# A change to a kernel

A Trainium2 kernel in raw Bass. Each change is traced through the code before it is run; then its result is given, and at the end why.

## The inputs

From the reference program:

~~~python
D_MODEL = 1024
BATCH = 1
SEQ = 256
DEPTH = 1
MEM_LEN = 256
MOBA_HEADS = D_MODEL // 128
MOBA_HEAD_DIM = 64
MOBA_WIDTH = MOBA_HEADS * MOBA_HEAD_DIM
MOBA_BLOCK = 256
MOBA_TOPK = 3
MOBA_Q_CHUNK = 32
GLA_HEADS = 4
GLA_VAL_DIM = (D_MODEL // 2) // GLA_HEADS
GLA_KEY_DIM = GLA_VAL_DIM // 2
GLA_K_WIDTH = GLA_HEADS * GLA_KEY_DIM
GLA_V_WIDTH = GLA_HEADS * GLA_VAL_DIM
GLA_GATE_RANK = 16
GLA_GATE_TEMP = 16.0
GLA_CHUNK = 64
MIX_WIDTH = MOBA_WIDTH + GLA_V_WIDTH
IN_SPLITS = (MOBA_WIDTH, MOBA_WIDTH, MOBA_WIDTH, GLA_K_WIDTH, GLA_K_WIDTH, GLA_V_WIDTH, GLA_V_WIDTH, GLA_GATE_RANK)
IN_WIDTH = 3 * MOBA_WIDTH + 2 * GLA_K_WIDTH + 2 * GLA_V_WIDTH + GLA_GATE_RANK
XATTN_HEADS = 4
XATTN_HEAD_DIM = D_MODEL // XATTN_HEADS
D_FF = 4 * D_MODEL
LN_EPS = 1e-5
RMS_EPS = 1e-6
DEEPNORM_ALPHA = (2.0 * DEPTH) ** 0.25
DEEPNORM_BETA = (8.0 * DEPTH) ** -0.25
kernel_name = "hymba_moba_gla_deepnorm_layer"
_drawn_inputs = setup_inputs
def setup_inputs(seed: int = 0) -> dict:
    key = jax.random.key(seed)
    ks = jax.random.split(key, 32)
    f32 = jnp.float32
    def nrm(k, shape, fan_in, gain=1.0):
        return jax.random.normal(k, shape, f32) * (gain * fan_in ** -0.5)
    L = DEPTH
    b = DEEPNORM_BETA
    in_gains = (1.0, 1.0, b, 1.0, 1.0, b, 1.0, 1.0)
    pieces = [nrm(ks[10 + i], (L, D_MODEL, w), D_MODEL, g) for i, (w, g) in enumerate(zip(IN_SPLITS, in_gains))]
    w_in = jnp.concatenate(pieces, axis=-1)
    xkv = jnp.concatenate([nrm(ks[20], (L, D_MODEL, D_MODEL), D_MODEL), nrm(ks[21], (L, D_MODEL, D_MODEL), D_MODEL, b)], axis=-1)
    return {
        "x": jax.random.normal(ks[0], (BATCH, SEQ, D_MODEL), f32),
        "mem": jax.random.normal(ks[1], (BATCH, MEM_LEN, D_MODEL), f32),
        "w_in": w_in,
        "w_gate_up": nrm(ks[2], (L, GLA_GATE_RANK, GLA_K_WIDTH), GLA_GATE_RANK),
        "b_gate": 0.1 * jax.random.normal(ks[3], (L, GLA_K_WIDTH), f32),
        "gla_norm_g": 1.0 + 0.02 * jax.random.normal(ks[4], (L, GLA_VAL_DIM), f32),
        "w_mix_o": nrm(ks[5], (L, MIX_WIDTH, D_MODEL), MIX_WIDTH, b),
        "ln1_g": 1.0 + 0.02 * jax.random.normal(ks[6], (L, D_MODEL), f32),
        "ln1_b": 0.02 * jax.random.normal(ks[7], (L, D_MODEL), f32),
        "w_xq": nrm(ks[8], (L, D_MODEL, D_MODEL), D_MODEL),
        "w_xkv": xkv,
        "w_xo": nrm(ks[9], (L, D_MODEL, D_MODEL), D_MODEL, b),
        "ln2_g": 1.0 + 0.02 * jax.random.normal(ks[22], (L, D_MODEL), f32),
        "ln2_b": 0.02 * jax.random.normal(ks[23], (L, D_MODEL), f32),
        "w_ff1": nrm(ks[24], (L, D_MODEL, D_FF), D_MODEL, b),
        "w_ff2": nrm(ks[25], (L, D_FF, D_MODEL), D_FF, b),
        "ln3_g": 1.0 + 0.02 * jax.random.normal(ks[26], (L, D_MODEL), f32),
        "ln3_b": 0.02 * jax.random.normal(ks[27], (L, D_MODEL), f32),
    }
def setup_inputs(seed=0):
    import zlib
    import numpy as np
    out = dict(_drawn_inputs(seed))
    spreads = {}
    factors = {'w_gate_up': 2.839,
     'b_gate': 7.089,
     'gla_norm_g': 25.296,
     'ln1_g': 2.716,
     'ln1_b': 2.861,
     'ln2_g': 7.664,
     'ln2_b': 7.863,
     'ln3_g': 7.821,
     'ln3_b': 8.73}
    for name, (base, spread) in spreads.items():
        noise = np.random.default_rng([zlib.crc32(name.encode()), seed]).standard_normal(out[name].shape)
        drawn = base * np.exp(spread * noise) if base else spread * noise
        out[name] = __import__('jax').numpy.asarray(drawn.astype(out[name].dtype))
    for name, factor in factors.items():
        out[name] = (out[name] * factor).astype(out[name].dtype)
    return out
~~~

## The kernel

This version passes the check below. Parts that the changes do not touch are left out, as marked.

~~~python
from contextlib import ExitStack
import numpy as np
import concourse.bass as bass
from concourse import mybir
D = 1024
S = 256
P = 128
HA, DA = 8, 64
HG, DK, DV = 4, 64, 128
CHUNK = 64
RANK = 16
HX, DX = 4, 256
F = 4 * D
GATE_TEMP = 16.0
LN_EPS, RMS_EPS = 1e-5, 1e-6
ALPHA = 2.0 ** 0.25
QA, KA, VA, QG, KG, VG, RG, GL = 0, 512, 1024, 1536, 1792, 2048, 2560, 3072
LEVELS = [64, 32, 16, 8, 4, 2, 1]
SLOPES = [2.0 ** (-8.0 * (h + 1) / HA) for h in range(HA)]
MASKED = -1e36
C_ID, C_DIST, C_MASK = 0, P, P + 3 * P
N_CONST = C_MASK + len(LEVELS) * P
WARM_UP = [512, 512, 128]
G = 8
def shape_constants():
    c = np.zeros((P, N_CONST), np.float32)
    c[:, C_ID:C_ID + P] = np.eye(P)
    q, k = np.arange(P)[:, None], np.arange(S)[None, :]
    c[:, C_DIST:C_DIST + P] = np.where(k[:, :P] <= q, k[:, :P] - q, MASKED)
    c[:, C_DIST + P:C_DIST + 3 * P] = np.where(k <= q + P, k - q - P, MASKED)
    s, t = np.arange(P)[:, None], np.arange(P)[None, :]
    for n, w in enumerate(LEVELS):
# ... lines 33 to 35 left out
CHUNKS = [
    ("w_in", "cols", QG), ("w_in", "cols", QA), ("w_in", "cols", KA), ("w_in", "cols", VA),
    ("w_in", "cols", VG), ("w_in", "cols", RG),
    ("w_xkv", "cols", 0), ("w_xkv", "cols", 512), ("w_xkv", "cols", 1024),
    ("w_mix_o", "rows", 0), ("w_mix_o", "rows", 512),
    ("w_xkv", "cols", 1536),
    ("w_xq", "cols", 0), ("w_xq", "cols", 512),
# ... lines 43 to 70 left out
FRONT_FILLS = (
    [("qg0", 0), ("qg1", 1), ("kg0", 2), ("kg1", 3), ("glr", 4), ("qa0", 5), ("qa1", 6), ("qa2", 7), ("qa3", 4), ("z", 0),
     ("ka0", 1), ("ka1", 2), ("ka2", 3), ("ka3", 0), ("va0", 2)]
    + [(f"score{h}", b) for h, b in enumerate((4, 5, 6, 7, 1, 3, 0, 2))] + [("va1", 4), ("vg0", 5), ("vg1", 1)]
# ... lines 75 to 87 left out
FILL = {}
for _name, _bank in FRONT_FILLS:
    FILL[_name] = (_bank, sum(b == _bank for b, _ in FILL.values()))
# ... lines 91 to 93 left out
FF_BASE = [sum(b == bank for b, _ in FILL.values()) for bank in range(8)]
def build(nc, x, lead, memT, w_in, w_glr, w_gate_up, b_gate, gla_norm_g, w_mix_o, ln1_g, ln1_b, w_xq, w_xkv,
# ... lines 96 to 101 left out
    with ctx:
        def sb(name, shape, dt=f32):
            return ctx.enter_context(nc.sbuf_tensor(name, shape, dt))
        def sem(name):
            return ctx.enter_context(nc.semaphore(name))
        raw = sb("raw", [P, RAW, 2048])
        w_hi = sb("w_hi", [P, 2, 2, 2048], f32r)
        w_lo = sb("w_lo", [P, 2, 2, 2048], f32r)
        actA = sb("actA", [P, 2, 8, S], f32r)
        actA_hi, actA_lo = actA[:, 0], actA[:, 1]
        actB = sb("actB", [P, 2, 8, S], f32r)
        actB_hi, actB_lo = actB[:, 0], actB[:, 1]
        X = sb("X", [P, 2, D])
        wglr = sb("wglr", [P, 8, RANK])
        wgu = sb("wgu", [6 * RANK, 256])
        wgu_split = sb("wgu_split", [6 * RANK, 256], f32r)
        glrT = sb("glrT", [6 * RANK, S], f32r)
        bgate = sb("bgate", [P, 2])
        headsel = sb("headsel", [P, 2])
        gnorm = sb("gnorm", [P, DV])
        negmax = sb("negmax", [P, 2 * HA])
        sums = sb("sums", [P, 2 * HA])
        rsums = sb("rsums", [P, 2 * HA])
        diag = sb("diag", [P, 8])
        ssq = sb("ssq", [P, 8])
# ... lines 127 to 133 stand in the diff
        cmax = sb("cmax", [P, 2 * HX])
        cneg = sb("cneg", [P, 2 * HX])
        csum = sb("csum", [P, 2 * HX])
        crec = sb("crec", [P, 2 * HX])
        with ExitStack() as first:
            const = first.enter_context(nc.sbuf_tensor("const", [P, N_CONST], f32))
            probs = first.enter_context(nc.sbuf_tensor("probs", [P, HA * 384], f32))
            probsT = first.enter_context(nc.sbuf_tensor("probsT", [P, HA * 384], f32))
            qk = first.enter_context(nc.sbuf_tensor("qk", [P, 2048], f32))
            values = first.enter_context(nc.sbuf_tensor("values", [P, 2048], f32))
# ... lines 144 to 147 left out
        again = sb("again", [P, N_CONST + 2 * HA * 384 + 2048 + 2048 + 2560 + 1536 + 512 + 512], f32r)
        at = dict(const=0, probs=N_CONST)
        at["probsT"] = at["probs"] + HA * 384
        at["qk"] = at["probsT"] + HA * 384
        at["values"] = at["qk"] + 2048
        at["gla"] = at["values"] + 2048
        at["att"] = at["gla"] + 2560
        at["reset"] = at["att"] + 1536
        at["qkdiag"] = at["reset"] + 512
        def shared(name, a, b):
            return again[:, at[name] + a:at[name] + b]
# ... lines 159 to 176 left out
        lnb = probsT[:, 2048:3072]
# ... lines 178 to 196 left out
        bank = [ctx.enter_context(nc.psum_tensor(f"bank{b}", [P, 512], f32)) for b in range(8)]
        bank_full = [sem(f"bank_full{b}") for b in range(8)]
        bank_free = [sem(f"bank_free{b}") for b in range(8)]
        raw_in = [sem(f"raw_in{r}") for r in range(RAW)]
        hi_done = sem("hi_done")
        lo_done = sem("lo_done")
        early_in = [sem(f"early_in{n}") for n in range(len(EARLY_LOADS))]
        wglr_zeroed, wglr_hi, wglr_lo = map(sem, ("wglr_zeroed", "wglr_hi", "wglr_lo"))
        wgu_hi, wgu_lo, glr_hi = map(sem, ("wgu_hi", "wgu_lo", "glr_hi"))
        early_hi, early_lo, first_x_hi = sem("early_hi"), sem("early_lo"), sem("first_x_hi")
        pool_lo = sem("pool_lo")
        rows_used = sem("rows_used")
        wglr_in, wgu_in, const_in, masks_in = map(sem, ("wglr_in", "wgu_in", "const_in", "masks_in"))
# ... lines 210 to 215 stand in the diff
        lev_q_zeroed = sem("lev_q_zeroed")
        bias_done, score_done, exp_done, prob_done = map(sem, ("bias_done", "score_done", "exp_done", "prob_done"))
        mix_hi = sem("mix_hi")
        right_done = sem("right_done")
        cright_done, cq_lo_done = sem("cright_done"), sem("cq_lo_done")
        expr_done, gate_done = sem("expr_done"), sem("gate_done")
        expo_done, decay_done, lev_done, qkdiag_done = map(sem, ("expo_done", "decay_done", "lev_done", "qkdiag_done"))
        ssq_done, meansq_done, rms_done, glao_done = map(sem, ("ssq_done", "meansq_done", "rms_done", "glao_done"))
        var_done, rstd_done, ln_done = map(sem, ("var_done", "rstd_done", "ln_done"))
        seeded = sem("seeded")
        yT_lo = sem("yT_lo")
        xT_hi = sem("xT_hi")
        cneg_done, cexp_done, cprob_done = map(sem, ("cneg_done", "cexp_done", "cprob_done"))
        mem_hi, mem_lo, mem_sum = sem("mem_hi"), sem("mem_lo"), sem("mem_sum")
        cq_hi_done, cT_hi_done = sem("cq_hi_done"), sem("cT_hi_done")
        cross_hi = sem("cross_hi")
        small_done, sq_done, hid_hi, hid_lo = map(sem, ("small_done", "sq_done", "hid_hi", "hid_lo"))
# ... lines 233 to 236 left out
        def freed(name):
            return bank_free[FILL[name][0]]
        def wait_out(eng, name):
            b, before = FILL[name]
            eng.wait_ge(bank_free[b], before + 1)
# ... lines 242 to 255 left out
        block_order = list(block_home)
# ... lines 257 to 266 left out
        def _(sp):
            def chunk_source(c, half):
                name, kind, at = CHUNKS[c]
                w = weights[name]
                if kind == "cols":
                    return w[half * 512:(half + 1) * 512, at:at + 512].rearrange("(a p) n -> p a n", p=P)
                return w[at + half * 256:at + (half + 1) * 256, :].rearrange("(a p) n -> p a n", p=P)
            def load(u, src, tiles):
                if u >= RAW:
                    wait_lo(sp, u - RAW)
                sp.dma_start(half_view(u).rearrange("p (a n) -> p a n", a=tiles), src).then_inc(raw_in[u % RAW], 16)
            def load_chunk(c):
                for half in range(2):
                    load(unit(c, half), chunk_source(c, half), 4 if CHUNKS[c][1] == "cols" else 2)
            def load_ln(n):
                g, b = ln_rows[n]
                sp.dma_start(lng, g.partition_broadcast(P)).then_inc(ln_in[n], 16)
                sp.dma_start(lnb, b.partition_broadcast(P)).then_inc(ln_in[n], 16)
            for n, (k0, k1) in enumerate(EARLY_LOADS):
                sp.dma_start(early_raw[:, k0:k1, :].rearrange("p k n -> p (k n)"),
                             lead[:, k0 * EARLY_ROW:k1 * EARLY_ROW]).then_inc(early_in[n], 16)
                if n == WGLR_BEHIND:
                    sp.dma_start(wglr[:].rearrange("p a n -> p (a n)"), w_glr).then_inc(wglr_in, 16)
            load_chunk(1)
            load_chunk(2)
            sp.dma_start(const[:, 0:C_MASK], consts[:, 0:C_MASK]).then_inc(const_in, 16)
            for c in range(3, 6):
                load_chunk(c)
            sp.dma_start(const[:, C_MASK:N_CONST], consts[:, C_MASK:N_CONST]).then_inc(masks_in, 16)
            load(MEM_UNIT, memT.rearrange("(a p) s -> p a s", p=P), 8)
            load_chunk(6)
            sp.dma_start(X[:], x.rearrange("(t p) n -> p t n", p=P)).then_inc(x_in, 16)
# ... lines 299 to 302 left out
            sp.wait_ge(bank_full[FILL["pv1"][0]], FILL["pv1"][1] + 1)
# ... lines 304 to 307 left out
            def load_ff1(u, g):
                sp.dma_start(raw[:, u % RAW, :].rearrange("p (a n) -> p a n", a=4),
                             ff1_src[u % 2][:, :, bass.ds(g * 512, 512)]).then_inc(raw_in[u % RAW], 16)
            def load_ff2(u, g):
                sp.dma_start(raw[:, u % RAW, :].rearrange("p (a n) -> p a n", a=2),
                             w_ff2[bass.ds(g * 512 + (u % 2) * 256, 256), :].rearrange("(a p) n -> p a n", p=P))\
                    .then_inc(raw_in[u % RAW], 16)
            for c, source, g in ((C_FF1_0, load_ff1, 0), (C_FF1_1, load_ff1, 1), (C_FF2_0, load_ff2, 0)):
                for half in range(2):
                    u = unit(c, half)
                    wait_lo(sp, u - RAW)
                    source(u, g)
                if c == C_FF1_0:
                    sp.wait_ge(ln_done, 4)
                    load_ln(1)
            u0 = unit(C_LOOP, 0)
            with sp.Fori(0, G // 2 - 1) as i:
                for n in range(4):
                    for half in range(2):
                        k = 2 * n + half
                        sp.wait_ge(lo_done, i * 8 + lo_count(u0 + k - RAW))
                        if n % 2 == 0:
                            load_ff1(u0 + k, i * 2 + 2 + n // 2)
                        else:
                            load_ff2(u0 + k, i * 2 + 1 + n // 2)
            for half in range(2):
                u = unit(C_LAST, half)
                wait_lo(sp, u - RAW)
# ... lines 336 to 346 stand in the diff
            pool.memset(reset[:], 1.0).then_inc(pool_link, 1)
            pool.memset(minus_half[:], -0.5).then_inc(half_done, 1)
            pool.wait_ge(pool_link, 1)
            pool.memset(reset[:, :].rearrange("p (c s) -> p c s", s=CHUNK)[:, :, 0:1], 0.0).then_inc(reset_done, 1)
            pool.memset(headsel[:], 0.0).then_inc(pool_link, 1)
            pool.wait_ge(pool_link, 2)
            pool.memset(headsel[0:64, 0:1], 1.0).then_inc(headsel_done, 1)
# ... lines 354 to 358 left out
            for h in range(HA):
                pool.tensor_scalar(probsT[:, h * 384:(h + 1) * 384], const[:, C_DIST:C_DIST + 384],
                                   SLOPES[h] * DA ** 0.5, None, ALU.mult).then_inc(bias_done, 1)
            for name in ("qg0", "qg1", "kg0", "kg1"):
                wait_out(pool, name)
            pool.tensor_tensor(qkdiag[:], qgT, kgT, ALU.mult).then_inc(qkdiag_done, 1)
# ... lines 365 to 370 left out
            for n in range(len(LEVELS) + 1):
                w = LEVELS[n] if n < len(LEVELS) else P
                def part(v, c):
# ... lines 374 to 382 left out
                pool.tensor_tensor(part(lev[n % 2], 0), part(kgT, 0), part(expo[n % 2], 0), ALU.mult).then_inc(lev_done, 1)
                if n == len(LEVELS):
                    pool.tensor_tensor(part(lev[n % 2], 1), part(qgT, 1), part(expo[n % 2], 1), ALU.mult)\
                        .then_inc(lev_done, 1)
                else:
                    for r in range(2):
                        own = slice(64 * r, 64 * r + 64)
# ... lines 390 to 392 left out
                        pool.tensor_tensor(lev_q[n % 2][own, :, r, :].rearrange("p a (b w) -> p a b w", w=w), q, e,
                                           ALU.mult).then_inc(lev_done, 1)
            pool.wait_ge(small_in, 32)
            for t in range(2):
                wait_out(pool, f"rg{t}")
                v = sg[:, t, :].rearrange("p (h n) -> p h n", h=HG)
                pool.tensor_tensor(v, v, gnorm[:, :].unsqueeze(1).to_broadcast([P, HG, DV]), ALU.mult)\
                    .then_inc(gate_done, 1)
            def lo_half(u, half):
                cut = slice(half * 1024, (half + 1) * 1024)
                pool.wait_ge(hi_done, hi_count(u))
                pool.tensor_tensor(w_lo[:, 0, 1, cut], half_view(u)[:, cut], w_hi[:, 0, 1, cut].bitcast(f32),
# ... lines 405 to 410 left out
            for n in range(3):
                if n == 1:
                    pool.wait_ge(ln_done, 4)
# ... lines 414 to 416 left out
                for t in range(2):
                    pool.wait_ge(var_done, 2 * n + t + 1)
                    pool.tensor_tensor(rstd[:, n, t, :], vareps[:, n, t, :], minus_half[:, 0:1], ALU.pow)\
                        .then_inc(rstd_done, 1)
                    if n == 1 and t == 0:
                        lo_half(unit(C_FF1_0, 1), 1)
                    if n == 1 and t == 0:
                        wait_out(pool, "yt01")
                        pool.wait_ge(xT_hi, 6)
# ... lines 426 to 431 stand in the diff
                act.wait_ge(raw_in[u % RAW], raw_count(u))
                if chunk is not None and chunk >= 2:
                    before = chunk - 2
                    if before in ROWS_END:
                        act.wait_ge(rows_used, ROWS_END[before])
                    elif before in CHUNK_END:
                        wait_full(act, CHUNK_END[before])
                    else:
                        act.wait_ge(bank_full[3], FF_BASE[3] + 1)
                act.copy(dst, half_view(u)).then_inc(hi_done, 1)
            def hi_half(c, half):
                hi(unit(c, half), w_hi[:, c % 2, half, :], c)
            def evacuate(name, dst, scale=None):
                b = wait_full(act, name)
                if scale is None:
                    return act.copy(dst, b[:, :]).then_inc(freed(name), 1)
                return act.mul(dst, b[:, :], scale).then_inc(freed(name), 1)
            def right(name):
                b = wait_full(act, name)
                dst, scale = block_home[name]
                if scale is None:
                    act.copy(dst, b[:, S:2 * S]).then_inc(right_done, 1)
                else:
                    act.mul(dst, b[:, S:2 * S], scale).then_inc(right_done, 1)
            act.wait_ge(half_done, 1)
            act.copy(diag[:], minus_half[:])
            for n, k0, k1, a, b in EARLY_CUTS[1:]:
                act.wait_ge(early_in[n], 16)
                act.copy(early_part(actA_hi, w_hi, k0, k1, a, b), early_raw[:, k0:k1, a:b]).then_inc(early_hi, 1)
# ... lines 461 to 480 left out
            act.activation(zabs, zabs, ACT.Exp, scale=-1.0).then_inc(act_link, 1)
# ... lines 482 to 489 left out
            def exps(h):
                for t, (a, b) in enumerate(((0, P), (P, 3 * P))):
# ... lines 492 to 496 left out
                    act.activation(v, v, ACT.Exp, bias=negmax[:, 2 * h + t:2 * h + t + 1], scale=-1.0,
# ... lines 498 to 521 left out
            def exp_r(t):
                b = wait_full(act, f"rg{t}")
                act.activation(sg[:, t, :], b[:, :], ACT.Exp, scale=-1.0).then_inc(expr_done, 1)
# ... lines 525 to 540 left out
            def seed(bank_at, t, c):
                act.mul(bank_at[:, :], X[:, t, c * 512:(c + 1) * 512], ALPHA).then_inc(seeded, 1)
            def decay(n):
                act.wait_ge(expo_done, n + 1)
                act.activation(expo[n % 2], expo[n % 2], ACT.Exp, scale=1.0 / GATE_TEMP).then_inc(decay_done, 1)
# ... lines 546 to 658 left out
            def seed_cross(t):
                act.wait_ge(ln_done, 2 * t + 2)
# ... lines 661 to 684 left out
            def hid(g2, f, n):
                act.wait_ge(sq_done, n)
                act.copy(actB_hi[:, 4 * g2 + 2 * f:4 * g2 + 2 * f + 2, :],
                         relu[:, f, :].rearrange("p (m s) -> p m s", m=2)).then_inc(hid_hi, 1)
            def hi_loop(k, half, i):
# ... lines 690 to 693 left out
                else:
                    act.wait_ge(bank_full[3], i * 2 + (FF_BASE[3] + 1 + k // 2))
                act.copy(w_hi[:, (C_LOOP + k) % 2, half, :], raw[:, u % RAW, :]).then_inc(hi_done, 1)
# ... lines 697 to 716 left out
            for t in range(2):
                act.wait_ge(ln_done, 4 + 2 * t + 2)
                for c in range(2):
                    b = 4 + 2 * t + c
                    act.wait_ge(bank_free[b], FF_BASE[b])
                    seed(bank[b], t, c)
            small_terms(0, [n + 1 for n in FF_BASE])
            hid(1, 0, 3)
            small_terms(1, [n + 1 for n in FF_BASE])
# ... lines 726 to 728 left out
            with act.Fori(0, G // 2 - 1) as i:
                for g in range(2):
                    n = 4 + 2 * g
                    hi_loop(2 * g + 1, 0, i)
                    hi_loop(2 * g + 1, 1, i)
                    act.wait_ge(hid_lo, i * 4 + (n - 3))
                    small_terms(0, [i * 2 + (n + 2 + g) for n in FF_BASE])
                    hid(g, 0, i * 4 + (n + 1))
                    act.wait_ge(hid_lo, i * 4 + (n - 2))
                    small_terms(1, [i * 2 + (n + 2 + g) for n in FF_BASE])
# ... lines 739 to 744 stand in the diff
            def link(ins):
                chain[0] += 1
                ins.then_inc(dve_link, 1)
                dve.wait_ge(dve_link, chain[0])
            def lo(u, dst, hi_part):
                dve.wait_ge(hi_done, hi_count(u))
                dve.tensor_tensor(dst, half_view(u), hi_part.bitcast(f32), ALU.subtract).then_inc(lo_done, 1)
            def lo_half(c, half):
                lo(unit(c, half), w_lo[:, c % 2, half, :], w_hi[:, c % 2, half, :])
# ... lines 754 to 756 left out
            for n, (load, k0, k1, a, b) in enumerate(EARLY_CUTS):
# ... lines 758 to 761 left out
                dve.tensor_tensor(early_part(actA_lo, w_lo, k0, k1, a, b), early_raw[:, k0:k1, a:b],
                                  early_part(actA_hi, w_hi, k0, k1, a, b).bitcast(f32), ALU.subtract).then_inc(early_lo, 1)
# ... lines 764 to 767 left out
            def left(name):
                b = wait_full(dve, name)
                dve.wait_ge(right_done, block_order.index(name) + 1)
                dst, scale = block_home[name]
                if scale is None:
                    dve.tensor_tensor(dst, b[:, 0:S], dst, ALU.add).then_inc(freed(name), 1)
                else:
                    dve.scalar_tensor_tensor(dst, b[:, 0:S], scale, dst, ALU.mult, ALU.add).then_inc(freed(name), 1)
            low_rows = slice(2 * RANK, 4 * RANK)
# ... lines 777 to 783 left out
            low_rows = slice(4 * RANK, 6 * RANK)
# ... lines 785 to 793 left out
            for f in range(2):
                i = dve.tensor_scalar(zlin[:, f * S:(f + 1) * S], b[:, f * S:(f + 1) * S], bgate[:, f:f + 1], None, ALU.add)
                i.then_inc(freed("z") if f == 1 else dve_link, 1)
            chain[0] += 1
            dve.wait_ge(dve_link, chain[0])
            wait_out(dve, "z")
            dve.scalar_tensor_tensor(zabs, zlin, -1.0, zlin, ALU.mult, ALU.max).then_inc(zabs_done, 1)
            lo_half(2, 1)
            dve.wait_ge(softplus_done, 1)
            link(dve.scalar_tensor_tensor(zlin, zlin, 0.0, zabs, ALU.min, ALU.subtract))
            dve.wait_ge(reset_done, 1)
            dve.tensor_tensor_scan(cum, reset[:], zlin, 0.0, ALU.mult, ALU.add).then_inc(cum_done, 1)
# ... lines 806 to 811 left out
            def score(h):
                b = wait_full(dve, f"score{h}")
                dve.wait_ge(bias_done, h + 1)
                for t, (a, e) in enumerate(((0, P), (P, 3 * P))):
                    i = dve.tensor_tensor_reduce(
                        out=probs[:, h * 384 + a:h * 384 + e], in0=b[:, a:e],
                        in1=probsT[:, h * 384 + a:h * 384 + e], scale=-DA ** -0.5, scalar=3e38,
                        op0=ALU.add, op1=ALU.min, accum_out=negmax[:, 2 * h + t:2 * h + t + 1])
                    i.then_inc(score_done if t == 0 else freed(f"score{h}"), 1)
            def norm(h):
                dve.wait_ge(exp_done, 2 * h + 2)
                link(dve.reciprocal(rsums[:, 2 * h:2 * h + 2], sums[:, 2 * h:2 * h + 2]))
                for t, (a, e) in enumerate(((0, P), (P, 3 * P))):
                    v = probs[:, h * 384 + a:h * 384 + e]
                    dve.tensor_scalar(v, v, rsums[:, 2 * h + t:2 * h + t + 1], None, ALU.mult).then_inc(prob_done, 1)
# ... lines 827 to 840 left out
            def exponents(n):
# ... lines 842 to 856 left out
                def last(c):
# ... lines 858 to 863 left out
                else:
# ... lines 865 to 868 left out
                    dve.tensor_tensor(ev[:, :, 3, :], cv[:, :, 3, :], last(2), ALU.add).then_inc(expo_done, 1)
# ... lines 870 to 882 left out
            def silu(t):
# ... lines 884 to 888 left out
                dve.tensor_tensor(v, v, b[:, :], ALU.mult).then_inc(freed(f"rg{t}"), 1)
# ... lines 890 to 925 left out
            def memk_sum(h):
                wait_out(dve, f"xk{h}1")
                parts = [(0, 1), (1, 2)] if h == 0 else [(0, 2)]
                for a, b in parts:
                    v = memk_halves[h][:, a:b]
                    i = dve.tensor_tensor(memkT[:, 2 * h + a:2 * h + b, :], v[:, :, 0, :], v[:, :, 1, :], ALU.add)
                    if b < 2:
                        link(i)
# ... lines 934 to 941 left out
            for t in range(2):
                b = bank[FILL[f"av{t}"][0]]
                for h in range(HG):
                    v = vg[:, t, h * DV:(h + 1) * DV]
                    k = 4 * t + 2 * (h // 2) + h % 2
                    i = dve.scalar_tensor_tensor(v, v, diag[:, k:k + 1], b[:, h * DV:(h + 1) * DV], ALU.mult, ALU.add)
                    i.then_inc(dve_link if h < HG - 1 else freed(f"av{t}"), 1)
                chain[0] += HG - 1
            for t in range(2):
                dve.wait_ge(ssq_done, 4 * t + 4)
                dve.wait_ge(dve_link, chain[0])
                dve.tensor_scalar(meansq[:, 4 * t:4 * t + 4], ssq[:, 4 * t:4 * t + 4], 1.0 / DV, RMS_EPS,
                                  ALU.mult, ALU.add).then_inc(meansq_done, 1)
            for t in range(2):
                dve.wait_ge(rms_done, t + 1)
                dve.wait_ge(gate_done, t + 1)
                for h in range(HG):
                    v = vg[:, t, h * DV:(h + 1) * DV]
                    dve.scalar_tensor_tensor(v, v, rms[:, 4 * t + h:4 * t + h + 1], sg[:, t, h * DV:(h + 1) * DV],
                                             ALU.mult, ALU.mult).then_inc(glao_done, 1)
# ... lines 962 to 964 left out
            lo_half(10, 1)
            lo_half(11, 0)
            lo_half(11, 1)
            def half_stats(n, t, c, banks):
                b, full, _ = banks[c]
                dve.wait_ge(full[0], full[1])
                dve.bn_stats(stats[:, n, t, c, :], b[:, :]).then_inc(dve_link, 1)
# ... lines 972 to 993 stand in the diff
                         (bank_full[FILL[f"{name}{t}{c}"][0]], FILL[f"{name}{t}{c}"][1] + 1),
                         freed(f"{name}{t}{c}")) for c in range(2)]
            def xpose(n, name):
                t, c = divmod(n % 4, 2)
                b = wait_full(dve, name)
                dve.wait_ge(xT_hi, n + 1)
                sl = (slice(None), slice(4 * c, 4 * c + 4), slice(t * P, (t + 1) * P))
# ... lines 1001 to 1015 left out
            def cq_left(h, m):
# ... lines 1017 to 1019 left out
                dve.tensor_tensor(v, b[:, 0:S], v, ALU.add).then_inc(freed(f"xq{h}{m}"), 1)
            def cq(h):
                sl = (slice(None), slice(2 * h, 2 * h + 2), slice(None))
# ... lines 1023 to 1039 left out
            def cmaxes(h):
                b = wait_full(dve, f"cs{h}")
                link(dve.tensor_reduce(cmax[:, 2 * h:2 * h + 2], b[:, :].rearrange("p (t m) -> p t m", t=2),
                                       AX.X, ALU.max))
                dve.tensor_scalar(cneg[:, 2 * h:2 * h + 2], cmax[:, 2 * h:2 * h + 2], -DX ** -0.5, None, ALU.mult)\
                    .then_inc(cneg_done, 1)
            def cnorm(h):
                dve.wait_ge(cexp_done, h + 1)
                wait_out(dve, f"cs{h}")
                link(dve.reciprocal(crec[:, 2 * h:2 * h + 2], csum[:, 2 * h:2 * h + 2]))
                for t in range(2):
                    v = cprobs[:, h, t, :]
                    dve.tensor_scalar(v, v, crec[:, 2 * h + t:2 * h + t + 1], None, ALU.mult).then_inc(cprob_done, 1)
# ... lines 1053 to 1094 left out
            def square(f, small, free):
                for m in range(2):
                    v = relu[:, f, m * S:(m + 1) * S]
                    dve.wait_ge(small_done, small + (2 * f + m + 1))
                    dve.tensor_tensor(v, bank[2 * f + m][:, 0:S], v, ALU.add).then_inc(bank_free[2 * f + m], 1)
                for m in range(2):
                    dve.wait_ge(bank_free[2 * f + m], free[2 * f + m])
# ... lines 1102 to 1114 left out
            def first_square(t):
                wait_out(dve, f"hid{t}")
                dve.tensor_tensor(relu[:, t, :], relu[:, t, :], relu[:, t, :], ALU.mult).then_inc(sq_done, 1)
# ... lines 1118 to 1159 left out
        def _(pe):
            def begin(name):
                b, before = FILL[name]
                if before:
                    pe.wait_ge(bank_free[b], before)
                return bank[b]
            def full(name):
                return bank_full[FILL[name][0]]
            def three(dst, stat, mov, start, stop, on=False):
                pe.matmul(dst, stat[0], mov[0], start=start, stop=False, skip_group_check=on)
                pe.matmul(dst, stat[0], mov[1], start=False, stop=False, skip_group_check=on)
                return pe.matmul(dst, stat[1], mov[0], start=False, stop=stop, skip_group_check=on)
# ... lines 1172 to 1177 left out
            A, B = (actA_hi, actA_lo), (actB_hi, actB_lo)
            def features(c, step, src, name, ready=None, between=None):
# ... lines 1180 to 1190 left out
                i.then_inc(full(name), 1)
            def tokens(c, t, src, name, between={}):
# ... lines 1193 to 1199 left out
                i.then_inc(full(name), 1)
            def rows(c, part, src, names, base, seeds, between={}):
                for t in range(2):
                    for n in range(2):
# ... lines 1204 to 1213 left out
                        if part == 1:
                            i.then_inc(full(names[2 * t + n]), 1)
# ... lines 1216 to 1229 left out
            banks = [begin(name) for name in first_names]
            b = begin("glr")
            def low_rank(a):
# ... lines 1233 to 1237 left out
                if a == 4:
                    i.then_inc(full("glr"), 1)
# ... lines 1240 to 1249 left out
            for k in range(8):
# ... lines 1251 to 1258 left out
                for m in range(4):
                    i = low(0, banks[m], k, m)
                    if k == 7:
                        i.then_inc(full(first_names[m]), 1)
            qa = [f"qa{m}" for m in range(4)]
            banks = []
            def queries(half):
# ... lines 1266 to 1272 left out
                for k in range(4 * half, 4 * half + 4):
                    for m in range(4):
                        i = low(1, banks[m], k, m)
                        if k == 7:
                            i.then_inc(full(qa[m]), 1)
# ... lines 1278 to 1283 left out
            i.then_inc(full("z"), 1)
            queries(1)
            for m in range(4):
# ... lines 1287 to 1295 left out
                i.then_inc(full(f"ka{m}"), 1)
            def score(h):
# ... lines 1298 to 1300 left out
                pe.matmul(b[:, P:3 * P], qaT[r, h // 2, P:S], kaT[r, h // 2, :], start=True, stop=True)\
                    .then_inc(full(f"score{h}"), 1)
            def transpose_probs(h):
# ... lines 1304 to 1307 left out
                i.then_inc(full(f"pt{h}"), 1)
# ... lines 1309 to 1329 left out
            i.then_inc(full("diag"), 1)
# ... lines 1331 to 1333 left out
            for n in range(2):
# ... lines 1335 to 1342 left out
                i.then_inc(full(f"pv{n}"), 1)
            def level(n):
# ... lines 1345 to 1350 left out
                i.then_inc(full(f"lv{n}"), 1)
            wait_lo(pe, MEM_UNIT)
            def off():
                pe.wait_ge(lev_done, 3 * len(LEVELS) + 2)
                banks = [begin("off0"), begin("off1")]
                for f in range(2):
                    for r in range(2):
                        v = lev[1][64 * r:64 * r + 64, f * S:(f + 1) * S]
                        i = pe.matmul(banks[r][:, f * P:(f + 1) * P], v[:, 0:P], v[:, P:S], start=True, stop=True)
                        if f == 1:
                            i.then_inc(full(f"off{r}"), 1)
            def memory_keys(h, m):
                c, at = 6 + h // 2, 2 * (h % 2) + m
# ... lines 1364 to 1372 left out
                i.then_inc(full(f"xk{h}{m}"), 1)
# ... lines 1374 to 1392 left out
            for t in range(2):
# ... lines 1394 to 1399 left out
                i.then_inc(full(f"av{t}"), 1)
# ... lines 1401 to 1403 left out
            def transpose_gla():
                for t in range(2):
# ... lines 1406 to 1409 left out
                    i.then_inc(full(f"gt{t}"), 1)
# ... lines 1411 to 1414 left out
            def transpose_x(n, t, name, halves=(0, 1)):
                for c in halves:
                    b = begin(f"{name}{t}{c}")
                    pe.wait_ge(ln_done, 4 * n + 2 * t + c + 1)
                    for m in range(4):
                        i = turn(b[:, m * P:(m + 1) * P], X[:, t, (4 * c + m) * P:(4 * c + m + 1) * P], m == 0)
                    i.then_inc(full(f"{name}{t}{c}"), 1)
# ... lines 1422 to 1426 left out
            def cscore(h):
# ... lines 1428 to 1437 left out
                i.then_inc(full(f"cs{h}"), 1)
            def ctranspose(h):
# ... lines 1440 to 1444 left out
                i.then_inc(full(f"cpt{h}"), 1)
            def cvalues(h):
                b = begin(f"cpv{h}")
                wait_out(pe, f"cpt{h}")
                for d in range(2):
                    for m in range(2):
                        k, at = 4 + 2 * (h // 2) + m, h % 2 * DX + d * P
# ... lines 1452 to 1454 left out
                i.then_inc(full(f"cpv{h}"), 1)
            def normed(name):
                return lambda c: [wait_out(pe, f"{name}{t}{c}") for t in range(2)]
            def block(c, m, name, ready=None):
# ... lines 1459 to 1469 left out
                i.then_inc(full(name), 1)
# ... lines 1471 to 1494 left out
            rows(14, 0, B, xo, 0, 4, between={
# ... lines 1496 to 1499 left out
            rows(15, 1, B, xo, 4, 4, between={(3, 2): lambda: transpose_x(1, 0, "yt", [0]), (3, 3): lambda: transpose_x(1, 0, "yt", [1])})
# ... lines 1501 to 1504 left out
            def transpose_hidden():
                for t in range(2):
# ... lines 1507 to 1510 left out
                    i.then_inc(full(f"ht{t}"), 1)
            def ff1(par, lo_need, free_need, between=None):
                for m in range(4):
                    pe.wait_ge(bank_free[m], free_need[m])
                    for k in range(8):
# ... lines 1516 to 1518 left out
                        pe.matmul(bank[m][:, :].rearrange("p (h s) -> p h s", h=2), w_hi[:, par, k // 4, a:a + P],
# ... lines 1520 to 1522 left out
                for m in range(4):
                    for k in range(8):
                        a = (k % 4) * 512 + m * P
                        i = pe.matmul(bank[m][:, S:2 * S], w_lo[:, par, k // 4, a:a + P], actA_hi[:, k, :],
                                      start=False, stop=k == 7, skip_group_check=True)
                    i.then_inc(bank_full[m], 1)
            def ff2(g2, par, lo_need, hid_need=None, first=False, last=False):
                if not first:
                    pe.wait_ge(hid_lo, hid_need)
                for t in range(2):
                    for n in range(2):
# ... lines 1534 to 1545 stand in the diff
                    i.then_inc(rows_used, 1)
            def need(c):
                return [lo_count(unit(c, half)) for half in range(2)]
            ff1(C_FF1_1 % 2, need(C_FF1_1), FF_BASE, between=transpose_hidden)
            ff2(0, C_FF2_0 % 2, need(C_FF2_0), first=True)
            with pe.Fori(0, G // 2 - 1) as i:
                for g in range(2):
                    c = C_LOOP + 2 * g
                    ff1(c % 2, [i * 8 + n for n in need(c)], [i * 2 + (n + 1 + g) for n in FF_BASE])
                    ff2(1 - g, (c + 1) % 2, [i * 8 + n for n in need(c + 1)], i * 4 + (2 + 2 * g))
            ff2(1, C_LAST % 2, need(C_LAST), 2 * G - 2, last=True)
# ... lines 1557 to 1576 left out
~~~

## The check

Each version is built for the chip and then run in the instruction-level simulator with its race detector on. The run must end, and the outputs must be finite and agree with the reference within bounds. A version can fail by a data race, a semaphore race, a deadlock, NaN or inf, wrong values, a read of memory that it has not written, or a refusal by the build. The simulator fills memory that was never written with NaN and refuses most reads of bytes that still belong to an earlier tile.

## Change 1, to the kernel above

~~~diff
--- before.py
+++ after.py
@@ -127,7 +127,7 @@
         meansq = sb("meansq", [P, 8])
         rms = sb("rms", [P, 8])
         minus_half = sb("minus_half", [P, 8])
-        stats = sb("stats", [P, 3, 2, 2, 6])
+        stats = sb("stats", [P, 3, 2, 3, 6])
         mv = sb("mv", [P, 3, 2, 2])
         vareps = sb("vareps", [P, 3, 2, 1])
         rstd = sb("rstd", [P, 3, 2, 1])
@@ -210,6 +210,8 @@
         small_in, x_in = sem("small_in"), sem("x_in")
         ln_in = [sem(f"ln_in{n}") for n in range(3)]
         out_done = sem("out_done")
+        quarter_full = sem("quarter_full")
+        left_done = sem("left_done")
         dve_link, act_link, pool_link = sem("dve_link"), sem("act_link"), sem("pool_link")
         zabs_done, softplus_done, cum_done = map(sem, ("zabs_done", "softplus_done", "cum_done"))
         reset_done, att_zeroed, headsel_done, half_done = map(sem, ("reset_done", "att_zeroed", "headsel_done", "half_done"))
@@ -336,11 +338,10 @@
                 load_ff2(u, G - 1)
             sp.wait_ge(ln_done, 8)
             load_ln(2)
-            for t in range(2):
-                for n in range(2):
-                    sp.wait_ge(ln_done, 8 + 2 * t + n + 1)
-                    cols = slice(n * 512, (n + 1) * 512)
-                    sp.dma_start(out[t * P:(t + 1) * P, cols], X[:, t, cols]).then_inc(out_done, 16)
+            for n, (t, c) in enumerate([(0, 0), (0, 1), (1, 1)]):
+                sp.wait_ge(ln_done, 8 + n + 1)
+                cols = slice(c * 512, (c + 1) * 512)
+                sp.dma_start(out[t * P:(t + 1) * P, cols], X[:, t, cols]).then_inc(out_done, 16)
             sp.wait_ge(out_done, 64)
         @block.gpsimd
         def _(pool):
@@ -426,6 +427,11 @@
                         sl = (slice(None), slice(4, 8), slice(0, P))
                         pool.tensor_tensor(actA_lo[sl], yT_half, actA_hi[sl].bitcast(f32), ALU.subtract)\
                             .then_inc(yT_lo, 1)
+            pool.wait_ge(ln_in[2], 32)
+            pool.wait_ge(rstd_done, 6)
+            pool.wait_ge(bank_free[6], FF_BASE[6] + 1)
+            pool.scalar_tensor_tensor(X[:, 1, 0:512], X[:, 1, 0:512], rstd[:, 2, 1, :], lnb[:, 0:512], ALU.mult, ALU.add)\
+                .then_inc(left_done, 1)
         @block.scalar
         def _(act):
             def hi(u, dst, chunk=None):
@@ -739,6 +745,8 @@
                     hi_loop(2 * g + 2, 0, i)
                     hid(g, 1, i * 4 + (n + 2))
                     hi_loop(2 * g + 2, 1, i)
+            act.wait_ge(left_done, 1)
+            act.dma_start(out[P:2 * P, 0:512], X[:, 1, 0:512]).then_inc(out_done, 16)
         @block.vector
         def _(dve):
             chain = [0]
@@ -972,22 +980,31 @@
                 chain[0] += 1
             def normalize(n, t, banks):
                 dve.wait_ge(dve_link, chain[0])
-                link(dve.bn_aggr(mv[:, n, t, :], stats[:, n, t, :, :].rearrange("p c k -> p (c k)")))
+                groups = 3 if n == 2 and t == 1 else 2
+                link(dve.bn_aggr(mv[:, n, t, :], stats[:, n, t, 0:groups, :].rearrange("p c k -> p (c k)")))
                 dve.tensor_scalar(vareps[:, n, t, :], mv[:, n, t, 1:2], LN_EPS, None, ALU.add).then_inc(var_done, 1)
                 dve.wait_ge(ln_in[n], 32)
                 cols = [slice(c * 512, (c + 1) * 512) for c in range(2)]
-                kept = [X[:, t, c] if n == 0 else b[:, :] for c, (b, _, _) in zip(cols, banks)]
+                last = n == 2 and t == 1
+                kept = [X[:, t, c] if n == 0 or last and c.start == 0 else b[:, :] for c, (b, _, _) in zip(cols, banks)]
                 for v, c, (b, _, free) in zip(kept, cols, banks):
                     dve.scalar_tensor_tensor(v, b[:, :], mv[:, n, t, 0:1], lng[:, c],
                                              ALU.subtract, ALU.mult).then_inc(free, 1)
                 dve.wait_ge(rstd_done, 2 * n + t + 1)
-                for v, c, (_, full, free) in zip(kept, cols, banks):
+                for v, c, (_, full, free) in list(zip(kept, cols, banks))[1 if last else 0:]:
                     dve.wait_ge(free, full[1])
                     dve.scalar_tensor_tensor(X[:, t, c], v, rstd[:, n, t, :], lnb[:, c],
                                              ALU.mult, ALU.add).then_inc(ln_done, 1)
             def layer_norm(n, t, banks):
-                for c in range(2):
+                for c in range(1 if n == 2 and t == 1 else 2):
                     half_stats(n, t, c, banks)
+                if n == 2 and t == 1:
+                    b, full, _ = banks[1]
+                    dve.wait_ge(quarter_full, 1)
+                    dve.bn_stats(stats[:, n, t, 1, :], b[:, 0:256]).then_inc(dve_link, 1)
+                    dve.wait_ge(full[0], full[1])
+                    dve.bn_stats(stats[:, n, t, 2, :], b[:, 256:512]).then_inc(dve_link, 1)
+                    chain[0] += 2
                 normalize(n, t, banks)
             def front_banks(t, name):
                 return [(bank[FILL[f"{name}{t}{c}"][0]],
@@ -1534,12 +1551,22 @@
                         b = bank[4 + 2 * t + n]
                         if first:
                             pe.wait_ge(seeded, 8 + 2 * t + n + 1)
-                        for k in range(4):
+                        end = last and t == 1 and n == 1
+                        for k in range(2 if end else 4):
                             if t == 0 and n == 0 and k % 2 == 0:
                                 pe.wait_ge(lo_done, lo_need[k // 2])
                             i = three(b[:, :], [a[:, 4 * g2 + k, t * P:(t + 1) * P] for a in B],
                                       [w[:, par, k // 2, (k % 2) * 1024 + n * 512:(k % 2) * 1024 + (n + 1) * 512]
                                        for w in (w_hi, w_lo)], False, last and k == 3, on=True)
+                        for part in range(2 if end else 0):
+                            for k in range(2, 4):
+                                at = (k % 2) * 1024 + n * 512 + part * 256
+                                i = three(b[:, part * 256:(part + 1) * 256],
+                                          [a[:, 4 * g2 + k, t * P:(t + 1) * P] for a in B],
+                                          [w[:, par, 1, at:at + 256] for w in (w_hi, w_lo)],
+                                          False, part == 1 and k == 3, on=True)
+                            if part == 0:
+                                i.then_inc(quarter_full, 1)
                         if last:
                             i.then_inc(bank_full[4 + 2 * t + n], 1)
                 if not last:
~~~

### Trace

1. Hunks in order.
- `stats` grows from `[P, 3, 2, 2, 6]` to `[P, 3, 2, 3, 6]`.
- New semaphores `quarter_full` and `left_done`.
- SP stores three output quarters, for (t, c) = (0,0), (0,1), (1,1).
- Pool gains a final `scalar_tensor_tensor` on `X[:, 1, 0:512]`, incrementing `left_done`.
- ACT stores `out[P:2 * P, 0:512]`.
- In `normalize`, the n=2, t=1 case aggregates three groups, keeps the left half in X, and skips the left half's last operation on DVE.
- `layer_norm` splits the statistics of bank 7 at column 256, behind `quarter_full`.
- PE `ff2(last=True)` splits k=2,3 of t=1, n=1 (bank 7) into two 256-column parts.

2. Space. `stats` goes from 3·2·2·6·4 = 288 to 432 bytes per partition, 144 more. The `RAW` value is in a left-out line, so no total can be formed; the growth is small. Old indexes `stats[:, n, t, c, :]` stay in bounds. For n < 2, or t = 0, `stats[:, n, t, 0:groups, :]` takes groups 0 and 1, the two that `half_stats` wrote. For (2,1), group 0 comes from `half_stats` with c=0, and groups 1 and 2 from the new calls. No unwritten group is read. The groups cover 512, 256 and 256 elements. Whether the aggregate weights them by count is not something the Trainium skill says; six values per group leave room for counts, and the printed lines show no contradiction.

3. DVE chain count. Before `normalize(2,1)`, `half_stats` adds 1 to `chain[0]` and the split adds 2, against three increments of `dve_link`. `dve.wait_ge(dve_link, chain[0])` therefore covers all three writes to `stats`. The count agrees.

4. Output stores. `ln_done` is 8 before the last norm. (2,0) brings 9 and 10. (2,1) now loops over `[1:]`, c=1 only, bringing 11. SP waits for 9, 10, 11 with n = 0, 1, 2, matching (0,0), (0,1), (1,1). Does anything still need 12? No printed line does. `out_done` receives 3·16 from SP's stores and 16 from ACT's, and its one wait is for 64, which only all four together reach. An intermediate value satisfies nothing, so the shared semaphore is harmless. An ACT-issued DMA takes the hardware path and is legal.

5. Pool's new operation. It reads X left, written by DVE's `scalar_tensor_tensor(v, b, mean, lng, ...)` with `.then_inc(free, 1)`; for c=0 `free` is bank 6's. Pool waits for `bank_free[6] >= FF_BASE[6] + 1`. FF_BASE counts the earlier fills of bank 6, and the FF accumulation is freed once, so the value is reached by exactly that operation. `lnb` is covered by `ln_in[2] >= 32`, both loads. `rstd[:, 2, 1, :]` is Pool's own output, the sixth `rstd_done` (2 per n, 3 values of n), and the wait is for 6. All operands are in SBUF, so the ban on PSUM for GpSimd is not touched. The Trainium skill does not say that this form is refused on GpSimd. ACT waits for `left_done` before its store. This path closes.

6. Does DVE overwrite X left while someone still reads it? The last reader of the old X is ACT's seed of bank 6, `act.mul(...).then_inc(seeded, 1)`. PE's first `ff2` waits for `seeded`, and DVE waits for bank 6 to be full before it acts. PE's transposes of X precede those fills in PE order. Closed. DVE's remaining operation for c=1 waits for `free >= full[1]` on bank 7, written by the preceding subtract. Closed.

7. PE indices. For t=1, n=1, `range(2)` handles k=0,1 over `b[:, :]`. For part 0, at = 512 (k=2) and 1536 (k=3); for part 1, 768 and 1792, the latter ending at 2048. Slot `w[:, par, 1, ...]` equals k//2 = 1. The lo waits for both halves were passed at t=0, n=0. Each column still gets four k-terms of three products. `bank_full[7]` is attached to the last matmul of part 1. Part 0 never gets `stop=True`; the Trainium skill states that on hardware `last_mm` has no effect and a synchronised read in mid-group is allowed. The arithmetic holds.

8. What is in flight when `quarter_full` becomes 1? It rides on part 0's last matmul: `if part == 0: i.then_inc(quarter_full, 1)`. PE goes straight on to part 1: two k values, three matmuls each, six matmuls writing `b[:, 256:512]` of bank 7. No PE wait stands between the parts. DVE does `dve.wait_ge(quarter_full, 1)` and then `bn_stats(stats[:, n, t, 1, :], b[:, 0:256])`, a read of bank 7 on all 128 partitions. The wait for `bank_full[7]` comes only after that read.

9. Are the two sides ordered by anything else? From PE to DVE, part 1 is ordered only with the second `bn_stats`, by `bank_full[7]`. From DVE to PE, no increment by the first `bn_stats` is waited on by PE. The accesses have disjoint bytes (columns 0–255 against 256–511) but share the bank and all four quadrants. The PSUM page of the Trainium skill states that a TensorE write and a VectorE read in one bank and quadrant collide even at disjoint columns, and that the guard must be by bank, not address. DVE may arrive late, since it has the t=0 norm and bank 6's statistics first, but no semaphore makes it late.

10. Contrast within the kernel: `left` reads `b[:, 0:S]` only after `right_done` for the same bank, and `square` reads the left half only after `small_done`. In the printed code, different engines take halves of a bank in sequence. The new read is the first printed one to overlap a writer's stream in its own bank.

11. Weighing. No wait cycle appears: PE never waits on the new semaphores, Pool waits on DVE's bank 6 subtract, which comes before DVE's last `rstd_done` wait, and `rstd_done` 6 precedes Pool's wait. Values look right if the access is tolerated. The one fault is the unordered pair on bank 7, PE part 1 against DVE's first split `bn_stats`. The forecast is a PSUM bank conflict reported as a data race; the doubt is whether disjoint columns are judged by bank, or only when they overlap in time.

Verdict before the run: it fails with a data race (chance of passing: 33 in 100).

### Result

The version was refused by the build.

~~~text
ValueError: I-373: Engine Pool is invalid for TensorScalarPtr instruction. Must be DVE. A scalar_tensor_tensor runs only on the Vector engine (DVE), and the compiler refuses the program. Use nc.vector.scalar_tensor_tensor
  line 1601, in kernel: build(nc, out=out, **args)
  line 346, in build: @block.gpsimd
  line 433, in _: pool.scalar_tensor_tensor(X[:, 1, 0:512], X[:, 1, 0:512], rstd[:, 2, 1, :], lnb[:, 0:512], ALU.mult, ALU.add)\
~~~

## Trying a fix

The message refuses `pool.scalar_tensor_tensor(X[:, 1, 0:512], ...)`, added by change 1: it becomes `TensorScalarPtr`, and that form runs only on DVE. This is a choice of engine, refused before any ordering matters. Every other printed `scalar_tensor_tensor` is issued by DVE. This repair forms X times `rstd[:, 2, 1, :]` plus `lnb` on Pool, so that DVE stays relieved of it. Pool already runs `tensor_tensor`, also with a `to_broadcast` operand for `gnorm`. A multiply by the broadcast `[P, 1]` value, then an add, gives the result. The add reads the product, so Pool needs a wait between them. Left-out lines hide the count of `pool_link`, whereas `left_done` is new: the multiply brings 1, the add 2, and ACT's store must wait for 2.

~~~diff
--- before.py
+++ after.py
@@ -431,6 +431,8 @@
             pool.wait_ge(rstd_done, 6)
             pool.wait_ge(bank_free[6], FF_BASE[6] + 1)
-            pool.scalar_tensor_tensor(X[:, 1, 0:512], X[:, 1, 0:512], rstd[:, 2, 1, :], lnb[:, 0:512], ALU.mult, ALU.add)\
+            pool.tensor_tensor(X[:, 1, 0:512], X[:, 1, 0:512], rstd[:, 2, 1, :].to_broadcast([P, 512]), ALU.mult)\
                 .then_inc(left_done, 1)
+            pool.wait_ge(left_done, 1)
+            pool.tensor_tensor(X[:, 1, 0:512], X[:, 1, 0:512], lnb[:, 0:512], ALU.add).then_inc(left_done, 1)
         @block.scalar
         def _(act):
@@ -746,5 +748,5 @@
                     hid(g, 1, i * 4 + (n + 2))
                     hi_loop(2 * g + 2, 1, i)
-            act.wait_ge(left_done, 1)
+            act.wait_ge(left_done, 2)
             act.dma_start(out[P:2 * P, 0:512], X[:, 1, 0:512]).then_inc(out_done, 16)
         @block.vector
~~~

Both new instructions are of a form that Pool already runs here, and every operand is in SBUF. The waits for `bank_free[6]`, `rstd_done` and `ln_in[2]` still stand before them, and ACT reads only after the add. No space is added. The open risk is the fault that the refusal hid: the first split `bn_stats` reads bank 7 while PE may write its other columns. The check may judge that pair by bytes or by bank, which leaves passing only somewhat likelier than not. Chance of passing: 62 in 100.

The patched version failed with a data race.

~~~text
PsumBankConflict: PSUM bank conflict (core 0): DVE READ(bank7) and the earlier PE WRITE(bank7) both use PSUM bank 7, partitions 0-31, and nothing orders them: the earlier instruction is PE instruction #2071 and engine DVE is only synchronized with PE instructions through #2065. Two engines may not access one 2048-byte PSUM bank within the same 32-partition quadrant at the same time, reads included and whether or not their bytes overlap (here partitions 0-127 on PE and 0-127 on DVE): the bank is one single-ported RAM per partition and the hardware does not arbitrate. On trn2 the NEFF runs to completion and NRT reports TRAINIUM_NC_ERROR_TYPE_PSUM_COLLISION (NRT_EXEC_COMPLETED_WITH_ERR, code 1004), a colliding read can return corrupted data and a colliding Activation or DVE write is mostly dropped; measured for every pairing of a PE write, an Activation read or write and a DVE read or write in one block, clean across quadrants and across banks. Order the two with a semaphore wait, or put them on different banks. (neuron-cc's scheduler fences such pairs, in a pass concourse does not run;
~~~

### A second try, on top of the first

The first fault is gone: the build accepts Pool's two instructions, and the fault hidden behind the refusal now shows. Steps 8 and 9 found it. DVE reads columns 0 to 255 of bank 7 after `quarter_full`, which rides on PE #2065; the six matmuls of part 1, #2066 to #2071, may still be writing the other columns. The unordered pair shares a bank and all four quadrants, so disjoint columns do not help. The line that sets it off puts `dve.wait_ge(full[0], full[1])` after the first split `bn_stats`. The simplest repair puts the wait for `bank_full[7]` before that read. Another bank for part 1 would need its own seed and every earlier partial sum. Making PE wait for DVE would stall PE between the parts.

~~~diff
--- before.py
+++ after.py
@@ -1004,6 +1004,6 @@
                     b, full, _ = banks[1]
                     dve.wait_ge(quarter_full, 1)
+                    dve.wait_ge(full[0], full[1])
                     dve.bn_stats(stats[:, n, t, 1, :], b[:, 0:256]).then_inc(dve_link, 1)
-                    dve.wait_ge(full[0], full[1])
                     dve.bn_stats(stats[:, n, t, 2, :], b[:, 256:512]).then_inc(dve_link, 1)
                     chain[0] += 2
~~~

`bank_full[7]` rides on PE's last matmul into bank 7, so both split reads follow every write there. The chain count stays at three, and PE waits for neither read, so no cycle arises. What the change sets out to do with the split sums, the left half on Pool and the store from ACT stays; only the forbidden overlap goes. What remains open is whether `bn_aggr` weights groups of 512, 256 and 256 elements, and whether Pool's broadcast agrees in value. Both look likely. Chance of passing: 86 in 100.

The patched version passed the check.

The run confirms that the build accepts the two `tensor_tensor` instructions, that the bank 7 race is gone and that the values agree with the reference, with `bn_aggr` over 512, 256 and 256 elements; the patched version was not run on a chip. The patch cures both faults. It gives up the overlap of the first split `bn_stats` with part 1, so the wait for `quarter_full` is redundant and PE's split serves nothing. The split sums, which the try said would stay, therefore stay in form only.

## Why change 1 failed

The deciding rule of the refusal, that a `scalar_tensor_tensor` runs only on DVE, comes from the message. Before the change DVE did this step itself. The second fault falls under the PSUM page of the Trainium skill: two engines need an order per bank and quadrant, whatever the columns. Before the change `half_stats` gave it, with its wait for `bank_full` before the read.

On a chip. The build refuses this version, so no program exists and nothing reaches a chip.

The trace in hindsight. Step 5 went wrong. It closed the path on having found no rule against the form on GpSimd, in place of a legality check of the new opcode. For legality it tested only that the operands were in SBUF. Step 11 then called the bank 7 pair "The one fault", and the verdict forecast a data race, so both missed the refusal. The printed kernel gave a hint: every other visible `scalar_tensor_tensor` is issued by `dve`, while Pool's visible compute is `memset`, `tensor_scalar` and `tensor_tensor`. That pattern proves no rule, but it marks the instruction as new to its engine, and a build refusal precedes any race.

Steps 8 and 9 named a second fault, and the first try's run bore them out once the refusal was gone. The doubt in step 11, whether disjoint columns are judged by bank, is settled: they are. The verdict was therefore right about a fault that the build kept from showing first.

To carry over. When a change moves an instruction to another engine, check that engine's right to that exact opcode as well as its operands' memory. A fused `scalar_tensor_tensor` is refused on Pool, though `tensor_tensor` is accepted there. A refusal by the build can hide a race, so finish the ordering check too.
